# A change to a kernel

A Trainium2 kernel in Tile. Each change is traced through the code before it is run; then its result is given, and at the end why.

## The inputs

From the reference program:

~~~python
D_MODEL = 1024
BATCH = 1
SEQ = 2048
DEPTH = 1
GRID_W = 64
HEAD_DIM = 64
NA_HEADS = D_MODEL // 256
NA_WIDTH = NA_HEADS * HEAD_DIM
NA_KR_MAX = 8
NA_KC = 16
MLA_HEADS = D_MODEL // 128
MLA_NOPE = 64
MLA_ROPE = 32
MLA_V = 64
MLA_Q_RANK = 384
MLA_KV_RANK = 256
MLA_WIDTH = MLA_HEADS * MLA_V
ROPE_THETA = 10000.0
Q_BLOCK = 128
CONV_WIDTH = D_MODEL // 4
CONV_K = 3
D_MIX = NA_WIDTH + MLA_WIDTH + CONV_WIDTH
D_IN = 3 * NA_WIDTH + MLA_Q_RANK + MLA_KV_RANK + MLA_ROPE + 3 * CONV_WIDTH
OUT_GROUPS = D_MIX // HEAD_DIM
D_FF = -(-8 * D_MODEL // (3 * 256)) * 256
EPS = 1e-6
kernel_name = 'hybrid_na_mla_shortconv_encoder'
_drawn_inputs = setup_inputs
def setup_inputs(seed: int = 0) -> dict:
    key = jax.random.key(seed)
    ks = jax.random.split(key, 24)
    f32 = jnp.float32
    def dense(k, shape, fan_in, mult=1.0):
        return jax.random.normal(k, shape, f32) * (mult * fan_in ** -0.5)
    def gain(k, shape):
        return 1.0 + 0.05 * jax.random.normal(k, shape, f32)
    def small(k, shape, s):
        return s * jax.random.normal(k, shape, f32)
    L = DEPTH
    return {
        'x': jax.random.normal(ks[0], (BATCH, SEQ, D_MODEL), f32),
        'c': jax.random.normal(ks[1], (BATCH, D_MODEL), f32),
        'positions': jnp.broadcast_to(jnp.arange(SEQ, dtype=jnp.int32), (BATCH, SEQ)),
        'norm1_g': gain(ks[2], (L, D_MODEL)),
        'norm2_g': gain(ks[3], (L, D_MODEL)),
        'w_ada': dense(ks[4], (L, D_MODEL, 6 * D_MODEL), D_MODEL, 0.5),
        'b_ada': small(ks[5], (L, 6 * D_MODEL), 0.02),
        'w_in': dense(ks[6], (L, D_MODEL, D_IN), D_MODEL),
        'na_q_g': gain(ks[7], (L, HEAD_DIM)),
        'na_k_g': gain(ks[8], (L, HEAD_DIM)),
        'na_rpb': small(ks[9], (L, NA_HEADS, 2 * NA_KR_MAX - 1, 2 * NA_KC - 1), 0.05),
        'mla_q_a_g': gain(ks[10], (L, MLA_Q_RANK)),
        'mla_kv_a_g': gain(ks[11], (L, MLA_KV_RANK)),
        'mla_w_uq': dense(ks[12], (L, MLA_Q_RANK, MLA_HEADS * (MLA_NOPE + MLA_ROPE)), MLA_Q_RANK),
        'mla_w_ukv': dense(ks[13], (L, MLA_KV_RANK, MLA_HEADS * (MLA_NOPE + MLA_V)), MLA_KV_RANK),
        'mla_qn_g': gain(ks[14], (L, MLA_NOPE)),
        'mla_kn_g': gain(ks[15], (L, MLA_NOPE)),
        'mla_qr_g': gain(ks[16], (L, MLA_ROPE)),
        'mla_kr_g': gain(ks[17], (L, MLA_ROPE)),
        'conv_w': dense(ks[18], (L, CONV_K, CONV_WIDTH), CONV_K),
        'conv_b': small(ks[19], (L, CONV_WIDTH), 0.02),
        'out_norm_g': gain(ks[20], (L, D_MIX)),
        'w_out': dense(ks[21], (L, D_MIX, D_MODEL), D_MIX),
        'w_gu': dense(ks[22], (L, D_MODEL, 2 * D_FF), D_MODEL),
        'w_down': dense(ks[23], (L, D_FF, D_MODEL), D_FF),
    }
def setup_inputs(seed=0):
    import zlib
    import numpy as np
    out = dict(_drawn_inputs(seed))
    spreads = {}
    factors = {'norm1_g': 3.715,
     'norm2_g': 4.034,
     'na_q_g': 8.0,
     'na_k_g': 8.0,
     'na_rpb': 8.0,
     'mla_q_a_g': 8.0,
     'mla_kv_a_g': 5.076,
     'mla_qn_g': 8.0,
     'mla_kn_g': 8.0,
     'mla_qr_g': 8.0,
     'mla_kr_g': 8.0,
     'conv_b': 64.0,
     'out_norm_g': 4.079}
    for name, (base, spread) in spreads.items():
        noise = np.random.default_rng([zlib.crc32(name.encode()), seed]).standard_normal(out[name].shape)
        drawn = base * np.exp(spread * noise) if base else spread * noise
        out[name] = __import__('jax').numpy.asarray(drawn.astype(out[name].dtype))
    for name, factor in factors.items():
        out[name] = (out[name] * factor).astype(out[name].dtype)
    return out
~~~

## The kernel

This version passes the check below. Parts that the changes do not touch are left out, as marked.

~~~python
import math
from collections import deque
from contextlib import ExitStack
from functools import partial
import numpy as np
import concourse.bass as bass
import concourse.tile as tile
from concourse import mybir
from concourse.masks import make_identity
from concourse._compat import with_exitstack
F32 = mybir.dt.float32
F32R = mybir.dt.float32r
# ... lines 13 to 16 left out
AX = mybir.AxisListType
# ... lines 18 to 20 left out
P = 128
T = 2048
D = 1024
KD = D // P
CH = 512
NCH = T // CH
NTT = CH // P
HD = 64
NAH = 4
MH = 8
NOPE = 64
ROPE = 32
QKD = NOPE + ROPE
QR = 384
KVR = 256
FF = 2816
NFF = FF // P
EPS = 1e-6
GW = 64
# ... lines 40 to 55 left out
RWIN = [(0, 11), (4, 15), (12, 15), (20, 12)]
CWIN = [(0, 24), (8, 32), (24, 32), (40, 24)]
# ... lines 58 to 68 left out
def encoder_trunk(ctx: ExitStack, tc: tile.TileContext, x, cols, pos, inv, rg, ind, sel, b_ada, w_ada, w_adat, crow, w_in, w_conv3,
                  nbias, w_uq, w_ukv, w_out, w_gu, w_down, out, dbg=None):
    nc = tc.nc
    v, s, g, pe = nc.vector, nc.scalar, nc.gpsimd, nc.tensor
    dma = nc.sync.dma_start
    const = ctx.enter_context(tc.tile_pool(name="const", bufs=1))
    dram = ctx.enter_context(tc.tile_pool(name="dram", bufs=1, space=DRAM))
# ... lines 76 to 82 stand in the diff
    knh, knl = scratch([MH * NOPE, T], "knh"), scratch([MH * NOPE, T], "knl")
    krh, krl = scratch([ROPE + 1, T], "krh"), scratch([ROPE, T], "krl")
    vd = scratch([T, MH * HD], "vd")
    nqh, nql = scratch([NAH * HD, T], "nqh"), scratch([NAH * HD, T], "nql")
    nkhd, nkld = scratch([NAH * HD, T], "nkhd"), scratch([NAH * HD, T], "nkld")
    nvt = scratch([T, NAH * HD], "nvt")
    ident = const.tile([P, P], F32, name="ident")
    make_identity(nc, ident)
# ... lines 91 to 100 left out
    a2 = const.tile([P, KD], F32, name="a2")
    b2 = const.tile([P, KD], F32, name="b2")
    g1b = const.tile([P, D], F32, name="g1b")
    g2b = const.tile([P, D], F32, name="g2b")
# ... lines 105 to 108 left out
    def rstd(dst, ssq, n, inv_n):
        g.tensor_scalar(dst, ssq, inv_n, EPS, ALU.mult, ALU.add)
        g.tensor_tensor(out=dst, in0=dst, in1=mh[:, 0:1].broadcast_to([P, n]), op=ALU.pow)
    with ExitStack() as c1:
        mk = lambda name, bufs, **kw: c1.enter_context(tc.tile_pool(name=name, bufs=bufs, reuse_waits="tile", **kw))
# ... lines 114 to 119 left out
        small = mk("small", 4)
# ... lines 121 to 124 left out
        lat = mk("lat", 2)
        ev = mk("ev", 2)
# ... lines 127 to 131 left out
            return banks["tp"].tile([P, CH], F32, name="tp")
# ... lines 133 to 142 left out
        def ada_load(i, f, e):
            wt = ada.tile([P, D], F32, name="wt")
            r0 = (2 * i + e) * D + f * P
# ... lines 146 to 156 left out
        def ada_rows(dst, c0, j):
            js = slice(j * CH, (j + 1) * CH)
            st = {}
            def load(k0):
                if k0 == 0:
                    dma(dst[:, js], b_ada[:, c0 + j * CH:c0 + (j + 1) * CH].broadcast_to([P, CH]))
                    st["acc"] = adacc.tile([P, CH], F32, name="acc")
                acc = st["acc"]
                wt = ada.tile([P, 2, CH], F32, name="wt")
                dma(wt, w_ada[k0 * P:(k0 + 2) * P, c0 + j * CH:c0 + (j + 1) * CH].rearrange("(k p) n -> p k n", p=P))
                for k in range(2):
                    ck = cact[:, k0 + k:k0 + k + 1]
                    if k0 + k == 0:
                        v.tensor_scalar(acc, wt[:, k], ck, None, ALU.mult)
                    else:
                        v.scalar_tensor_tensor(acc, wt[:, k], ck, acc, ALU.mult, ALU.add)
            def put():
                ps = bank_tp()
                pe.matmul(ps, ones_f, st["acc"], start=True, stop=True)
                v.tensor_tensor(out=dst[:, js], in0=dst[:, js], in1=ps, op=ALU.add)
# ... lines 177 to 220 left out
        def split_w(raw, kk, n, eng=v):
# ... lines 222 to 229 left out
            raw = wr.tile([P, 2, CH], F32, name="raw")
# ... lines 231 to 234 left out
        stream, loaded, split, taken = [], [], [], [0]
# ... lines 236 to 238 left out
        def split_upto(n, eng=v):
# ... lines 240 to 249 left out
        side, slow, rare, ticks = deque(), deque(), deque(), [0]
# ... lines 251 to 278 left out
        def proj(hT, nk, n, before=None):
# ... lines 280 to 293 left out
        def split_scaled(tp, hi, lo, gcol, w=P):
# ... lines 295 to 299 left out
            xx = xp.tile([P, D], F32, name="xx")
# ... lines 301 to 310 left out
        def scale_x(xt, rx, c0=0, c1=D):
# ... lines 312 to 315 left out
        def modulate(tp, hT, f, eng, scalar=False):
            th = hp.tile([P, CH], F32R, name="hh")
            tl = hp.tile([P, CH], F32R, name="hl")
            s.activation(th, tp, AF.Identity, scale=a1[:, f:f + 1], bias=b1[:, f:f + 1])
            hf = junkp.tile([P, CH], F32, name="hf", bufs=2)
# ... lines 321 to 326 left out
        def p_cq(c, ps, then=None):
# ... lines 328 to 419 left out
                    tg = junkp.tile([P, CH], F32, name="hf", bufs=2)
# ... lines 421 to 455 left out
            gc = junkp.tile([P, CH], F32, name="hf", bufs=2)
            s.activation(gc, ps[2], AF.Copy)
            return gc
        def conv(c, j, ps, gc=None):
            tok0 = c * CH
            ut = cv.tile([P, CH + 4], F32, name="ut")
            gb = cv.tile([P, CH + 2], F32, name="gb")
# ... lines 463 to 566 left out
        for k0 in range(0, KD, 2):
# ... lines 568 to 586 left out
        with ExitStack() as c0:
            for name, n in (("tp", 1), ("mm", 7)):
                banks[name] = c0.enter_context(tc.tile_pool(name=name + "0", bufs=n, reuse_waits="tile", space=PSUM))
# ... lines 590 to 632 left out
        banks.update(tp=mk("ptp", 2, space=PSUM), mm=mk("pmm", 6, space=PSUM))
        rest = [lambda f=f, e=e: ada_cols(1, f, ada_load(1, f, e), e, a2, b2, C_N2)
                for f in range(KD) for e in range(2)]
        for d, c0 in ((g1b, 2 * D), (g2b, 5 * D)):
# ... lines 637 to 642 left out
        def drain():
            while side:
                tick()
        with tc.manual_schedule(engines={ET.PE, ET.SP}):
            for c in range(NCH):
# ... lines 648 to 654 left out
                drain()
# ... lines 656 to 664 left out
                drain()
# ... lines 666 to 669 left out
                drain()
# ... lines 671 to 673 left out
                drain()
# ... lines 675 to 693 left out
    mk4 = lambda name, bufs, **kw: c4.enter_context(tc.tile_pool(name=name, bufs=bufs, reuse_waits="tile", **kw))
    with ExitStack() as c3:
        mk3 = lambda name, bufs, **kw: c3.enter_context(tc.tile_pool(name=name, bufs=bufs, reuse_waits="tile", **kw))
# ... lines 697 to 703 left out
            kh = hd.tile([QKD + 1, T], F32R, name="kh")
# ... lines 705 to 722 left out
            ps = pmx.tile([P, 2, CH], F32, name="ps")
# ... lines 724 to 731 left out
        with ExitStack() as c2:
            mk = lambda name, bufs, **kw: c2.enter_context(tc.tile_pool(name=name, bufs=bufs, reuse_waits="tile", **kw))
# ... lines 734 to 751 left out
            def load_unit(r, cg):
# ... lines 753 to 759 left out
                rows = nvt.rearrange("(r q) d -> q r d", q=GW)[c0:c0 + wc]
# ... lines 761 to 771 left out
            def scores(r, cg, h):
                r0, nr = RWIN[r]
                c0, wc = CWIN[cg]
# ... lines 775 to 795 left out
                tp = pst.tile([P, CH], F32, name="tp")
# ... lines 797 to 820 left out
            units = [(r, cg, h) for r in range(4) for cg in range(4) for h in range(NAH)]
            prs, pts = {}, {}
            S1, S2 = 3, 5
            M0 = len(units) - 22
            NKA = (len(raws) - 18, len(raws) - 4)
            with tc.manual_schedule(engines={ET.SP}):
# ... lines 827 to 838 left out
                for i in range(len(units) + S2):
# ... lines 840 to 844 left out
                    if i < len(units):
                        r, cg, h = units[i]
# ... lines 847 to 853 left out
                        prs[i] = scores(*units[i])
                    if 0 <= i - S1 < len(units):
                        pts[i - S1] = flip(*units[i - S1], prs.pop(i - S1))
                    w = i - S2
                    if 0 <= w < len(units) and w % 2:
                        r, cg, h = units[w]
                        values(r, cg, h // 2, (pts.pop(w - 1), pts.pop(w)))
                hds.append(mk3("hdb", 1, side="right"))
                load_head(1)
        mk = mk3
        tTa = mk4("tTa", 1)
        small = mk4("small3", 4)
        t2 = mk4("t2", 6)
# ... lines 867 to 873 stand in the diff
        mo = mk("mo", 1)
        pmi = mk("pmi", 1, space=PSUM)
        pso = mk("pso", 1, space=PSUM)
        pst = mk("pst", 2, space=PSUM)
        def tmp(dt=F32):
            return t2.tile([P, CH], dt, name="t2")
        indf = sqp.tile([P, KD * 16], F32, name="indf")
        selr = sqp.tile([48, KD * P], F32R, name="selr")
        rhl = sqp.tile([48, CH], F32R, name="rhl")
        v.memset(rhl.bitcast(F32), 0.0)
        dma(indf, ind)
        for hf in range(2):
# ... lines 886 to 912 stand in the diff
            raws, sqs = {}, []
            order = (0, 1, 6, 7, 2, 3, 4, 5)
            def stats():
                for e in range(4):
                    f, sq = sqs.pop(0)
                    pe.matmul(st[e * 32:e * 32 + 16], indf[:, f * 16:(f + 1) * 16], sq, start=f in order[:4],
# ... lines 919 to 927 stand in the diff
                    g.tensor_tensor(out=sq, in0=raw, in1=raw, op=ALU.mult)
                else:
                    s.activation(sq, raw, AF.Square)
                sqs.append((f, sq))
                if i in (1, 3):
                    load(order[i + 3])
                if i % per == per - 1:
                    yield
                if i == 5:
                    stats()
            yield
            stats()
            yield
            v2 = tmp()
# ... lines 942 to 965 left out
        NP = T // P // 2
# ... lines 967 to 970 left out
        def put_max(u, m4):
            h, qc = u
            qh = heads[h][0]
            tp = pmi.tile([P, CH], F32, name="mi")
            pe.transpose(out=tp[:NTT, :P], in_=m4, identity=ident)
            mr = mxp.tile([NTT, P], F32R, name="mr")
            v.tensor_copy(mr, tp[:NTT, :P])
            dma(qh[QKD:QKD + 1, qc * CH:(qc + 1) * CH].bitcast(F32).rearrange("o (a b) -> o a b", a=NTT),
                mr.bitcast(F32))
        def pv(u, kp, tl):
            vt = heads[u[0]][4]
            for e in range(2):
                pe.matmul(tl["op"][e * HD:(e + 1) * HD], vt[:, 2 * kp + e], tl["p"][kp][:, e], start=kp == 0,
                          stop=kp == NP - 1, skip_group_check=True)
        def finish(u, tl):
            h, qc = u
# ... lines 987 to 994 stand in the diff
            if u == mla[-1] and stage < 3:
                pass
            elif u == mla[-1] and stage == 3:
                tl["sp"] = pmi.tile([P, CH], F32, name="mi")
                for e in range(2):
                    pe.matmul(tl["sp"][:1], ones_f[:, 0:1], acc[:, e], start=e == 0, stop=e == 1)
            elif stage == 0:
                g.tensor_tensor(out=acc[:, 0], in0=acc[:, 0], in1=acc[:, 1], op=ALU.add)
            elif stage == 1:
                tl["ah"] = mo.tile([P, CH], F32R, name="ah")
                s.activation(tl["ah"], acc[:, 0], AF.Copy)
            elif stage == 2:
                tl["al"] = mo.tile([P, CH], F32R, name="al")
                g.tensor_tensor(out=tl["al"], in0=acc[:, 0], in1=tl["ah"].bitcast(F32), op=ALU.subtract)
# ... lines 1009 to 1012 left out
            else:
                s2 = ms.tile([1, CH], F32, name="s2")
                s.activation(s2, tl["sp"][:1], AF.Square, scale=math.sqrt(EPS))
                dma(s2d[h:h + 1, qc * CH:(qc + 1) * CH], s2)
        def score(u, kp):
            h, qc = u
            qh, ql, kh, kl, _ = heads[h]
            qsl = slice(qc * CH, (qc + 1) * CH)
            st = pst.tile([P, 2, CH], F32, name="st")
            for e in range(2):
                ks = slice((2 * kp + e) * P, (2 * kp + e + 1) * P)
                pe.matmul(st[:, e], kh[:, ks], qh[:, qsl], start=True, stop=False)
                pe.matmul(st[:, e], kh[:QKD, ks], ql[:, qsl], start=False, stop=False)
                pe.matmul(st[:, e], kl[:, ks], qh[:QKD, qsl], start=False, stop=True)
            return st
        def weights(u, kp, st, tl):
            p = pw.tile([P, 2, CH], F32, name="p32")
            s.activation(p, st, AF.Exp, scale=SC)
            tl["p"][kp] = p
        def add_sums(kp, tl):
            acc, p = tl["acc"], tl["p"]
            if kp:
                a = p[0] if kp == 1 else acc
                g.tensor_tensor(out=acc[:, 0], in0=a[:, 0], in1=p[kp][:, 0], op=ALU.add)
                v.tensor_tensor(out=acc[:, 1], in0=a[:, 1], in1=p[kp][:, 1], op=ALU.add)
# ... lines 1038 to 1043 stand in the diff
            for n in range(0, nslots + 6, 2):
                ui, kp = n // NP, n % NP
                u = mla[ui] if n < nslots else None
                tail = ui >= len(mla) - 2
                prev = mla[ui - 1] if ui else None
                nxt = mla[ui + 2] if u and ui + 2 < len(mla) else None
                if u:
                    h, qc = u
                    if kp == 0:
                        state[u] = dict(p={}, op=None, acc=acp.tile([P, 2, CH], F32, name="acc"))
                        if nxt:
                            mxs[nxt] = new_max()
                    if kp == 4 and qc == 0 and 0 < h < MH - 1:
# ... lines 1057 to 1067 left out
                if n and n - 2 < nslots:
                    pu, pk = mla[(n - 2) // NP], (n - 2) % NP
                    ptl = state[pu]
# ... lines 1071 to 1076 left out
                if u:
                    if nxt:
                        max_step(*nxt, kp + 1, mxs[nxt])
                    add_sums(kp, tl)
                    weights(u, kp + 1, score(u, kp + 1), tl)
                    if kp == 0 and ui + 1 < len(mla) and mla[ui + 1] in mxs:
                        m4 = gather_max(mla[ui + 1])
# ... lines 1084 to 1089 stand in the diff
                            sums(prev, state[prev], stage)
                            if stage == 4:
                                del state[prev]
                if ui == len(mla) - 3 and kp == NP - 2:
                    mT = []
                    spare = pmx.tile([P, 2, CH], F32, name="ps")
                    nbank = iter(range(2 * KD))
                    side = mix_in(0, lambda n: tTa.tile([P, KD, CH], F32R, name=n), lambda: spare[:, next(nbank) % 2], mT, (v, g), 2, 1)
                    next(side)
# ... lines 1099 to 1109 stand in the diff
    xsp = mq("xs", 4)
    bankp = mk4("bank", 8, space=PSUM)
# ... lines 1112 to 1126 stand in the diff
        units.extend((len(stream) - 1, e) for e in range(n))
    def unit_split(raw, e):
        raw, kk = raw
        w = wsp.tile([P, 2, CH], F32R, name="whl")
# ... lines 1131 to 1145 stand in the diff
        r0, r1 = st["raw"]
        blocks = {"B11": r0[:, :, :P], "B12": r0[:, :, P:], "B21": r1[:, :, :P], "B22": r1[:, :, P:]}
        name = ORDER[e]
        def comb(out, a, b, op):
            t = t2.tile([P, KH, P], F32, name="t2")
            g.tensor_tensor(out=t, in0=a, in1=b, op=op)
            st[out] = t
        if name == "T2":
            comb("T1", blocks["B12"], blocks["B11"], ALU.subtract)
            comb("T2", blocks["B22"], st["T1"], ALU.subtract)
        elif name == "T3":
            comb("T3", blocks["B22"], blocks["B12"], ALU.subtract)
        elif name == "T4":
            comb("T4", blocks["B21"], st["T2"], ALU.subtract)
        src = blocks.get(name)
        if src is None:
            src = st[name]
        w = wsp.tile([P, 2, KH, P], F32R, name="whl")
# ... lines 1164 to 1187 stand in the diff
        i = taken[0]
        taken[0] += 1
        li = units[i][0]
        room = AHEAD
        j = li + 1
        while j < len(stream) and room >= stream[j][0]:
            room -= stream[j][0]
            j += 1
        while len(loaded) < min(j, len(stream)):
            loaded.append(stream[len(loaded)][1]())
        while len(done) < min(i + 4, len(units)):
            k, e = units[len(done)]
            if k >= len(loaded):
                break
            done.append(stream[k][2](loaded[k], e))
        return done[i]
    def step(side, n=1):
# ... lines 1205 to 1215 stand in the diff
            xs = []
# ... lines 1217 to 1225 stand in the diff
                    sl = slice(t * P, (t + 1) * P)
# ... lines 1227 to 1310 stand in the diff
        a = bank()
        prod(a, "A11", True)
        p1 = ev.tile([P, CH], F32, name="ev")
        s.activation(p1, a, AF.Copy)
        b = bank()
# ... lines 1316 to 1326 stand in the diff
        after(1, 1, u3)
# ... lines 1328 to 1337 stand in the diff
                gates[i, j] = ev.tile([P, CH], F32, name="ev")
            else:
                gates[i, j] = t
            s.activation(gates[i, j], t, AF.Silu)
        def up(i, j, t):
# ... lines 1343 to 1411 stand in the diff
def _bias_tables(rpb):
    rows = T // GW
    outs = []
    for rc in range(3):
        rgi = (0, 1, 3)[rc]
        for cc in range(3):
            cgi = (0, 1, 3)[cc]
            r0, nr = RWIN[rgi]
            c0, wc = CWIN[cgi]
            rq = np.arange(8)[:, None, None, None] + 8 * rgi
            cq = np.arange(16)[None, :, None, None] + 16 * cgi
            rk = np.arange(nr)[None, None, :, None] + r0
            ck = np.arange(wc)[None, None, None, :] + c0
# ... lines 1425 to 1432 left out
    return np.ascontiguousarray(np.concatenate(outs, axis=1))
# ... lines 1434 to 1439 left out
def _layout(i):
    z = {k: np.asarray(a) for k, a in i.items()}
    dup = lambda a: np.concatenate([a, a])
    rows = np.concatenate([
# ... lines 1444 to 1468 left out
def kernel(**inputs):
# ... lines 1470 to 1473 left out
    for name, a in _layout(inputs).items():
        a = np.ascontiguousarray(a)
        arrays[f"in_{name}"] = a
        args.append(nc.dram_tensor(f"in_{name}", a.shape, mybir.dt.from_np(a.dtype), kind="ExternalInput").ap())
# ... lines 1478 to 1482 left out
~~~

## The check

Each version is built for the chip and then run in the instruction-level simulator with its race detector on. The run must end, and the outputs must be finite and agree with the reference within bounds. A version can fail by a data race, a semaphore race, a deadlock, NaN or inf, wrong values, a read of memory that it has not written, or a refusal by the build. The simulator fills memory that was never written with NaN and refuses most reads of bytes that still belong to an earlier tile. Tile gives a tile its slot at its first write; tiles of one tag take their slots in the order in which the code first writes them, while other ready work may be reordered; a deadlock over slots is found when the kernel is built.

## Change 1, to the kernel above

~~~diff
--- before.py
+++ after.py
@@ -76,7 +76,7 @@
     def scratch(shape, name):
         return dram.tile(shape, F32, name=name)
     mixT = scratch([D, T], "mixT")
-    mixU = scratch([MH * HD, T], "mixU")
+    wdt = scratch([2 * FF, CH], "wdt")
     s2d = scratch([MH, T], "s2d")
     qnh, qnl = scratch([MH * NOPE, T], "qnh"), scratch([MH * NOPE, T], "qnl")
     qrh, qrl = scratch([MH * ROPE, T], "qrh"), scratch([MH * ROPE, T], "qrl")
@@ -867,7 +867,7 @@
         dwr = mk4("dwr", 4)
         c5 = ctx.enter_context(ExitStack())
         sqp = c5.enter_context(tc.tile_pool(name="sqp", bufs=1, reuse_waits="tile"))
-        xnp = c5.enter_context(tc.tile_pool(name="xnp", bufs=1, reuse_waits="tile"))
+        egp = c5.enter_context(tc.tile_pool(name="egp", bufs=2, reuse_waits="tile"))
         pw = mk("pw", 6)
         acp = mk("acp", 2)
         ms = mk("ms", 1)
@@ -886,27 +886,40 @@
             it = tmp()
             dma(it[:48], sel[:, hf * CH:(hf + 1) * CH])
             v.tensor_copy(selr[:, hf * CH:(hf + 1) * CH], it[:48])
-        def dw_load(w, gb, row0, n, half, k0):
-            hs = slice(half * CH, (half + 1) * CH)
+        def dw_load(w, row0, k0, n, c0):
             kk = min(2, n - k0)
             raw = dwr.tile([P, 2, CH], F32, name="draw")
-            dma(raw[:, :kk], w[row0 + k0 * P:row0 + (k0 + kk) * P, hs].rearrange("(k p) n -> p k n", p=P))
-            g.tensor_tensor(out=raw[:, :kk], in0=raw[:, :kk], in1=gb[:, None, hs].broadcast_to([P, kk, CH]),
-                            op=ALU.mult)
+            dma(raw[:, :kk], w[row0 + k0 * P:row0 + (k0 + kk) * P, c0:c0 + CH].rearrange("(k p) n -> p k n", p=P))
             return raw, kk
+        def wd_combos():
+            hr = FF // 2
+            wt = tTa.tile([P, KD, CH], F32, name="wt", tag="th")
+            blocks = lambda k: [wt[:, 4 * (k % 2) + e] for e in range(4)]
+            def load(k):
+                for e, t in enumerate(blocks(k)):
+                    r0 = (e // 2) * hr + k * P
+                    dma(t, w_down[r0:r0 + P, (e % 2) * CH:(e % 2 + 1) * CH])
+            load(0)
+            for k in range(NFF // 2):
+                yield
+                if k + 1 < NFF // 2:
+                    load(k + 1)
+                b11, b12, b21, b22 = blocks(k)
+                for i, (o, x0, x1) in enumerate(((b11, b12, b11), (b12, b22, b12), (b22, b22, b11), (b21, b21, b22))):
+                    yield
+                    g.tensor_tensor(out=o, in0=x0, in1=x1, op=ALU.subtract)
+                    r0 = (0, 2, 1, 3)[i] * hr + k * P
+                    dma(wdt[r0:r0 + P, :], o)
         def mix_in(c, pool, bank, res, adders, per, bper):
             csl = slice(c * CH, (c + 1) * CH)
             mh_, ml_ = pool("th"), pool("tl")
             e2 = sqp.tile([16, CH], F32, name="e2")
             g.memset(e2, EPS)
             dma(e2[4:12], s2d[:, csl])
-            lat = xnp.tile([P, NTT, CH], F32, name="xn")
             halves = lambda ap: ap.rearrange("(f p) n -> p f n", p=P)
             def load(f0):
                 f1 = f0 + 2
                 dma(mh_[:, f0:f1].bitcast(F32), halves(mixT[f0 * P:f1 * P, csl]))
-                if 2 <= f0 < 6:
-                    dma(lat[:, f0 - 2:f1 - 2], halves(mixU[(f0 - 2) * P:(f1 - 2) * P, csl]))
             load(0)
             load(6)
             st = bank()
@@ -919,9 +932,6 @@
                               stop=f in order[4:], skip_group_check=True)
             for i, f in enumerate(order):
                 raw = mh_[:, f].bitcast(F32)
-                if 2 <= f < 6:
-                    adders[f % 2].tensor_tensor(out=lat[:, f - 2], in0=raw, in1=lat[:, f - 2], op=ALU.add)
-                    raw = lat[:, f - 2]
                 raws[f] = raw
                 sq = tmp()
                 if c > 1:
@@ -987,8 +997,13 @@
             qsl = slice(qc * CH, (qc + 1) * CH)
             o = mo.tile([P, CH], F32, name="o", bufs=2)
             s.activation(o, tl["op"], AF.Copy)
-            dma(mixT[256 + h * HD:256 + (h + 1) * HD, qsl], o[:HD])
-            dma(mixU[h * HD:(h + 1) * HD, qsl], o[HD:])
+            tl["o"] = o, mo.tile([HD, CH], F32, name="o2")
+            dma(tl["o"][1], o[HD:])
+        def join(u, tl):
+            h, qc = u
+            o, o2 = tl["o"]
+            g.tensor_tensor(out=o2, in0=o2, in1=o[:HD], op=ALU.add)
+            dma(mixT[256 + h * HD:256 + (h + 1) * HD, qc * CH:(qc + 1) * CH], o2)
         def sums(u, tl, stage):
             h, qc = u
             acc = tl["acc"]
@@ -1038,6 +1053,7 @@
         for u in mla[:2]:
             put_max(u, gather_max(u))
         state = {}
+        combos = wd_combos()
         m4 = None
         nslots = len(mla) * NP
         with tc.manual_schedule(engines={ET.PE, ET.Activation, ET.DVE, ET.Pool}):
@@ -1084,6 +1100,10 @@
                     if kp == 2 and m4 is not None:
                         put_max(mla[ui + 1], m4)
                         m4 = None
+                if n >= 16 and n % 4 == 0:
+                    next(combos, None)
+                if prev and kp == 2:
+                    join(prev, state[prev])
                 if prev:
                     for stage, at in enumerate((0, 2, 2, 4, 4)):
                         if kp == at:
@@ -1099,11 +1119,12 @@
                 if tail and u:
                     next(side, None)
                 if ui == len(mla) - 1 and kp == 2 and u:
-                    pre = [dw_load(w_out, g1b, 0, KD, 0, k0) for k0 in (0, 2)]
+                    pre = [dw_load(w_out, 0, k0, KD, 0) for k0 in (0, 2)]
             for _ in side:
                 pass
     PAIRS = NCH // 2
     KH = KD // 2
+    NK = NFF // 2
     mq = lambda name, bufs, **kw: c4.enter_context(tc.tile_pool(name=name, bufs=bufs, reuse_waits="tile", side="right", **kw))
     blk = mq("blk", 1)
     wsp = mq("wsp", 6)
@@ -1112,15 +1133,9 @@
     bank = lambda: bankp.tile([P, CH], F32, name="bk")
     x1d = scratch([T, D], "x1d")
     h2d = scratch([D, T], "h2d")
-    actd = scratch([FF, T], "actd")
-    def split2(src, n=2):
-        out = []
-        for e in range(n):
-            w = wsp.tile([P, 2, CH], F32R, name="whl")
-            s.activation(w[:, 0], src[:, e], AF.Copy)
-            v.tensor_tensor(out=w[:, 1], in0=src[:, e], in1=w[:, 0].bitcast(F32), op=ALU.subtract)
-            out.append(w)
-        return out
+    actd = scratch([PAIRS * 7 * NK * P, CH], "actd")
+    ss2 = small.tile([P, 2 * NTT, 2], F32, name="ss2", bufs=1)
+    rs2 = small.tile([P, 2 * NTT], F32, name="rs2", bufs=1)
     stream, loaded, units, done = [], list(pre), [], []
     def item(raws, load, prep, n):
         stream.append((raws, load, prep))
@@ -1131,15 +1146,16 @@
         s.activation(w[:, 0], raw[:, e], AF.Copy)
         v.tensor_tensor(out=w[:, 1], in0=raw[:, e], in1=w[:, 0].bitcast(F32), op=ALU.subtract)
         return w
-    def rows_of(w, gb, row0, n, half):
-        for k0 in range(0, n, 2):
-            item(1, partial(dw_load, w, gb, row0, n, half, k0), unit_split, min(2, n - k0))
     ORDER = ("B11", "T2", "B21", "T3", "T1", "T4", "B22")
+    LEFT = ("A11", "S2", "A12", "S3", "S1", "A22", "S4")
     def gate_load(f, u):
         raws = []
         for kh in range(2):
             raw = dwr.tile([P, KH, 2 * P], F32, name="draw")
-            dma(raw, w_gu[kh * KH * P:(kh + 1) * KH * P, u * FF + f * P:u * FF + (f + 2) * P].rearrange("(k p) n -> p k n", p=P))
+            for j in range(2):
+                c0 = u * FF + (j * NK + f) * P
+                dma(raw[:, :, j * P:(j + 1) * P],
+                    w_gu[kh * KH * P:(kh + 1) * KH * P, c0:c0 + P].rearrange("(k p) n -> p k n", p=P))
             raws.append(raw)
         return {"raw": raws}
     def gate_prep(st, e):
@@ -1164,24 +1180,26 @@
         s.activation(w[:, 0], src, AF.Copy)
         v.tensor_tensor(out=w[:, 1], in0=src, in1=w[:, 0].bitcast(F32), op=ALU.subtract)
         return w
-    def act_load(ff, c):
-        raw = dwr.tile([P, 2, CH], F32, name="draw")
-        dma(raw, actd[ff * P:(ff + 2) * P, c * CH:(c + 1) * CH].rearrange("(k p) n -> p k n", p=P))
-        return raw, 2
+    def down_rows(name):
+        if name[0] == "B":
+            return w_down, (int(name[1]) - 1) * NK * P, (int(name[2]) - 1) * CH
+        return wdt, (int(name[1]) - 1) * NK * P, 0
+    act_row = lambda p, op: (p * 7 + LEFT.index(op)) * NK * P
     for c in range(NCH):
         for half in range(2):
-            rows_of(w_out, g1b, 0, KD, half)
+            for k0 in range(0, KD, 2):
+                item(1, partial(dw_load, w_out, 0, k0, KD, half * CH), unit_split, 2)
     for p in range(PAIRS):
-        for f in range(0, NFF, 2):
+        for f in range(NK):
             for u in range(2):
                 item(2, partial(gate_load, f, u), gate_prep, 7)
-        for c in (2 * p, 2 * p + 1):
-            for half in range(2):
-                for ff in range(0, NFF, 2):
-                    item(1, partial(dw_load, w_down, g2b, ff * P, 2, half, 0), unit_split, 0)
-                    item(1, partial(act_load, ff, c), unit_split, 0)
-                    i = len(stream)
-                    units.extend((i - 2 + k, e) for e in range(2) for k in range(2))
+        for op, name in zip(LEFT, ORDER):
+            w, r0, c0 = down_rows(name)
+            for k0 in range(0, NK, 2):
+                item(1, partial(dw_load, actd, act_row(p, op), k0, NK, 0), unit_split, 0)
+                item(1, partial(dw_load, w, r0, k0, NK, c0), unit_split, 0)
+                i = len(stream)
+                units.extend((i - 2 + k, e) for e in range(min(2, NK - k0)) for k in range(2))
     taken = [0]
     AHEAD = 3
     def unit_next():
@@ -1205,11 +1223,21 @@
         for _ in range(n):
             for gen in side:
                 next(gen, None)
+    def drain(side):
+        for gen in side:
+            for _ in gen:
+                pass
     def three(ps, th, tl, wh, wl, first, last):
         pe.matmul(ps, th, wh, start=first, stop=False, skip_group_check=True)
         pe.matmul(ps, th, wl, start=False, stop=False, skip_group_check=True)
         pe.matmul(ps, tl, wh, start=False, stop=last, skip_group_check=True)
-    def out_proj(c, lhs, side):
+    pending = []
+    def stores():
+        while pending:
+            dma(*pending.pop(0))
+    def tokens(c, t):
+        return slice(c * CH + t * P, c * CH + (t + 1) * P)
+    def out_proj(c, lhs, side, x1=None):
         for half in range(2):
             hs = slice(half * CH, (half + 1) * CH)
             ps = [bank() for _ in range(NTT)]
@@ -1217,9 +1245,11 @@
             for k in range(KD):
                 w = unit_next()
                 if k == 2:
+                    stores()
+                if k == 3:
                     for t in range(NTT):
-                        xx = xsp.tile([P, CH], F32, name="xs")
-                        dma(xx, x[c * CH + t * P:c * CH + (t + 1) * P, hs])
+                        xx = xsp.tile([P, CH], F32, name="xs") if x1 is None else x1[:, t, hs]
+                        dma(xx, x[tokens(c, t), hs])
                         xs.append(xx)
                 th, tl = lhs[k]
                 for t in range(NTT):
@@ -1227,84 +1257,138 @@
                     three(ps[t], th[:, sl], tl[:, sl], w[:, 0], w[:, 1], k == 0, k == KD - 1)
                 step(side)
             for t in range(NTT):
-                v.tensor_tensor(out=xs[t], in0=xs[t], in1=ps[t], op=ALU.add)
-            for t in range(NTT):
-                dma(x1d[c * CH + t * P:c * CH + (t + 1) * P, hs], xs[t])
-        for gen in side:
-            for _ in gen:
-                pass
-    def norm2(c, name):
-        yield
-        yield
-        x1 = blk.tile([P, NTT, D], F32, name=name)
-        for t in range(NTT):
-            dma(x1[:, t], x1d[c * CH + t * P:c * CH + (t + 1) * P, :])
+                eg = egp.tile([P, CH], F32, name="eg")
+                v.tensor_tensor(out=eg, in0=ps[t], in1=g1b[:, hs], op=ALU.mult)
+                g.tensor_tensor(out=xs[t], in0=xs[t], in1=eg, op=ALU.add)
+                if x1 is None:
+                    s.activation(eg, xs[t], AF.Square, accum_out=ss2[:, (c - 2) * NTT + t, half:half + 1])
+                pending.append((x1d[tokens(c, t), hs], xs[t]))
+        drain(side)
+    def norm2(x1, h):
         yield
         ss = small.tile([P, NTT, 2], F32, name="ss3")
-        for hf in range(2):
-            for t in range(NTT):
+        for t in range(NTT):
+            for hf in range(2):
                 s.activation(tmp(), x1[:, t, hf * CH:(hf + 1) * CH], AF.Square, accum_out=ss[:, t, hf:hf + 1])
+            if t % 2:
+                yield
         s1 = small.tile([P, NTT], F32, name="s13")
         v.reduce_sum(s1, ss, axis=AX.X)
         rs = small.tile([P, NTT], F32, name="rs3")
         rstd(rs, s1, NTT, 1.0 / D)
+        yield
         for t in range(NTT):
             v.tensor_scalar(x1[:, t], x1[:, t], rs[:, t:t + 1], None, ALU.mult)
         yield
         yield
-        yield
-        hs = []
         for f in range(KD):
             yield
             tp = bank()
             for t in range(NTT):
                 pe.transpose(out=tp[:, t * P:(t + 1) * P], in_=x1[:, t, f * P:(f + 1) * P], identity=ident)
-            h = tmp()
-            s.activation(h, tp, AF.Identity, scale=a2[:, f:f + 1], bias=b2[:, f:f + 1])
-            hs.append(h)
-            if f % 2:
-                for e in range(2):
-                    dma(h2d[(f - 1 + e) * P:(f + e) * P, c * CH:(c + 1) * CH], hs[f - 1 + e])
-    PLACE = {"A11": "th", "S2": "tl", "A12": "q0", "S3": "q1", "S1": "q2", "A22": "m0", "S4": "m1"}
-    spare = [t2]
-    def block_load(p, i, j, k):
-        a = spare[0].tile([P, CH], F32, name="t2" if spare[0] is t2 else "ev")
-        f, c = j * KH + k, 2 * p + i
-        dma(a, h2d[f * P:(f + 1) * P, c * CH:(c + 1) * CH])
-        return a
+            s.activation(h[:, f], tp, AF.Identity, scale=a2[:, f:f + 1], bias=b2[:, f:f + 1])
+    def norm2_later():
+        s1 = small.tile([P, 2 * NTT], F32, name="s12", bufs=1)
+        v.reduce_sum(s1, ss2, axis=AX.X)
+        rstd(rs2, s1, 2 * NTT, 1.0 / D)
+        for i in range(2 * NTT):
+            for half in range(2):
+                xa = n2.tile([P, CH], F32, name="n2")
+                dma(xa, x1d[tokens(2, i), half * CH:(half + 1) * CH])
+                yield
+                v.tensor_scalar(xa, xa, rs2[:, i:i + 1], None, ALU.mult)
+                yield
+                tp = bank()
+                for j in range(KH):
+                    pe.transpose(out=tp[:, j * P:(j + 1) * P], in_=xa[:, j * P:(j + 1) * P], identity=ident)
+                h = n2.tile([P, KH, P], F32, name="n2")
+                for j in range(KH):
+                    f = half * KH + j
+                    s.activation(h[:, j], tp[:, j * P:(j + 1) * P], AF.Identity, scale=a2[:, f:f + 1], bias=b2[:, f:f + 1])
+                pending.append((h2d[half * CH:(half + 1) * CH, tokens(2, i)].rearrange("(j p) n -> p j n", p=P), h))
+                yield
+    PLACE = {"A11": "th", "S2": "tl", "A12": "q1", "S3": "m0", "S1": "m1", "A22": "q0", "S4": "q2"}
+    def block(name):
+        return blk.tile([P, KD, CH], F32, name=name)
+    def hi_lo(S, op):
+        if op not in S:
+            name = PLACE[op]
+            S[op] = (tTa if name in ("th", "tl") else blk).tile([P, 2, KH, CH], F32R, name=name)
+        return S[op]
     def put(S, op, k, src):
-        if op not in S:
-            pool = tTa if PLACE[op] in ("th", "tl") else blk
-            S[op] = pool.tile([P, 2, KH, CH], F32R, name=PLACE[op])
-        s.activation(S[op][:, 0, k], src, AF.Copy)
-        v.tensor_tensor(out=S[op][:, 1, k], in0=src, in1=S[op][:, 0, k].bitcast(F32), op=ALU.subtract)
-    def operands_early(p, S):
+        d = hi_lo(S, op)
+        s.activation(d[:, 0, k], src, AF.Copy)
+        v.tensor_tensor(out=d[:, 1, k], in0=src, in1=d[:, 0, k].bitcast(F32), op=ALU.subtract)
+    def first_early(S, h0, h1):
         for k in range(KH):
-            a11, a12 = block_load(p, 0, 0, k), block_load(p, 0, 1, k)
-            a21, a22 = block_load(p, 1, 0, k), block_load(p, 1, 1, k)
+            put(S, "A11", k, h0[:, k])
+            put(S, "A12", k, h0[:, KH + k])
+            yield
+            t = tmp()
+            g.tensor_tensor(out=t, in0=h1[:, k], in1=h1[:, KH + k], op=ALU.add)
+            g.tensor_tensor(out=t, in0=t, in1=h0[:, k], op=ALU.subtract)
+            put(S, "S2", k, t)
+            yield
+    def first_late(S, h0, h1):
+        for k in range(KH):
+            t = tmp()
+            g.tensor_tensor(out=t, in0=h0[:, k], in1=h1[:, k], op=ALU.subtract)
+            put(S, "S3", k, t)
+        for k in range(KH):
+            t = tmp()
+            g.tensor_tensor(out=t, in0=h1[:, k], in1=h1[:, KH + k], op=ALU.add)
+            put(S, "S1", k, t)
+        a22, s4 = [], []
+        for k in range(KH):
+            t = xsp.tile([P, CH], F32, name="xs")
+            v.tensor_copy(t, h1[:, KH + k])
+            a22.append(t)
+        s2 = hi_lo(S, "S2").bitcast(F32)
+        for k in range(KH):
+            t = ev.tile([P, CH], F32, name="ev")
+            g.tensor_tensor(out=t, in0=h0[:, KH + k], in1=s2[:, 0, k], op=ALU.subtract)
+            g.tensor_tensor(out=t, in0=t, in1=s2[:, 1, k], op=ALU.subtract)
+            s4.append(t)
+        for k in range(KH):
+            put(S, "A22", k, a22[k])
+        for k in range(KH):
+            put(S, "S4", k, s4[k])
+    def operands(p, S):
+        for k in range(KH):
+            a = []
+            for i in range(2):
+                for j in range(2):
+                    t = tmp()
+                    f, c = j * KH + k, 2 * p + i
+                    dma(t, h2d[f * P:(f + 1) * P, c * CH:(c + 1) * CH])
+                    a.append(t)
+            a11, a12, a21, a22 = a
+            for _ in range(4):
+                yield
             put(S, "A11", k, a11)
             put(S, "A12", k, a12)
+            yield
+            put(S, "A22", k, a22)
             g.tensor_tensor(out=a22, in0=a21, in1=a22, op=ALU.add)
+            yield
             put(S, "S1", k, a22)
-            s2 = spare[0].tile([P, CH], F32, name="t2" if p == 0 else "ev")
-            g.tensor_tensor(out=s2, in0=a22, in1=a11, op=ALU.subtract)
-            put(S, "S2", k, s2)
             g.tensor_tensor(out=a21, in0=a11, in1=a21, op=ALU.subtract)
+            yield
             put(S, "S3", k, a21)
+            g.tensor_tensor(out=a22, in0=a22, in1=a11, op=ALU.subtract)
             yield
-    def operands_late(p, S):
-        for k in range(KH):
-            a22, a12 = block_load(p, 1, 1, k), block_load(p, 0, 1, k)
-            put(S, "A22", k, a22)
-            for e in range(2):
-                g.tensor_tensor(out=a12, in0=a12, in1=S["S2"][:, e, k].bitcast(F32), op=ALU.subtract)
+            put(S, "S2", k, a22)
+            g.tensor_tensor(out=a12, in0=a12, in1=a22, op=ALU.subtract)
+            yield
             put(S, "S4", k, a12)
-    def gate_set(S, after):
+            for _ in range(4):
+                yield
+    def gate_set(S, after, side):
         def prod(ps, op, first):
             w = unit_next()
+            d = hi_lo(S, op)
             for k in range(KH):
-                ks = slice(k * P, (k + 1) * P)
-                th, tl = S[op][:, 0, k], S[op][:, 1, k]
+                th, tl = d[:, 0, k], d[:, 1, k]
                 pe.matmul(ps, w[:, 0, k], th, start=first and k == 0, stop=False, skip_group_check=True)
                 pe.matmul(ps, w[:, 0, k], tl, start=False, stop=False, skip_group_check=True)
                 pe.matmul(ps, w[:, 1, k], th, start=False, stop=k == KH - 1, skip_group_check=True)
@@ -1316,11 +1400,13 @@
         prod(b, "S2", True)
         u2 = ev.tile([P, CH], F32, name="ev")
         v.tensor_tensor(out=u2, in0=p1, in1=b, op=ALU.add)
+        step(side)
         prod(a, "A12", False)
         after(0, 0, a)
         prod(b, "S3", False)
         u3 = ev.tile([P, CH], F32, name="ev")
         v.tensor_tensor(out=u3, in0=p1, in1=b, op=ALU.add)
+        step(side)
         c = bank()
         prod(c, "S1", True)
         v.tensor_tensor(out=u3, in0=u3, in1=c, op=ALU.add)
@@ -1328,10 +1414,11 @@
         prod(b, "A22", False)
         v.tensor_tensor(out=p1, in0=p1, in1=b, op=ALU.add)
         after(1, 0, p1)
+        step(side)
         prod(c, "S4", False)
         v.tensor_tensor(out=u2, in0=u2, in1=c, op=ALU.add)
         after(0, 1, u2)
-    def gate_up(p, f, S):
+    def gate_up(p, f, S, side):
         gates, outs = {}, {}
         def gate(i, j, t):
             if (i, j) == (0, 0):
@@ -1343,69 +1430,111 @@
             sg = gates[i, j]
             (v if (i, j) == (0, 0) else g).tensor_tensor(out=sg, in0=sg, in1=t, op=ALU.mult)
             outs[i, j] = sg
-        gate_set(S, gate)
+        gate_set(S, gate, side)
         stores()
-        gate_set(S, up)
-        for (i, j), t in outs.items():
-            rows, csl = slice((f + j) * P, (f + j + 1) * P), slice((2 * p + i) * CH, (2 * p + i + 1) * CH)
-            pending.append((actd[rows, csl], t))
-    pending = []
-    def stores():
-        while pending:
-            dma(*pending.pop(0))
-    def down(c, half, side, n_side=1):
-        hs = slice(half * CH, (half + 1) * CH)
-        ps = [bank() for _ in range(NTT)]
+        gate_set(S, up, side)
+        a11, a12, a21, a22 = outs[0, 0], outs[0, 1], outs[1, 0], outs[1, 1]
+        def out(op, t):
+            r0 = act_row(p, op) + f * P
+            pending.append((actd[r0:r0 + P, :], t))
+        def comb(op, x0, x1, kind, eng):
+            t = xsp.tile([P, CH], F32, name="xs")
+            eng.tensor_tensor(out=t, in0=x0, in1=x1, op=kind)
+            out(op, t)
+            return t
+        out("A11", a11)
+        out("A22", a22)
+        comb("S3", a11, a21, ALU.subtract, v)
+        t = comb("S1", a21, a22, ALU.add, g)
+        t = comb("S2", t, a11, ALU.subtract, v)
+        out("A12", a12)
+        comb("S4", a12, t, ALU.subtract, v)
+    def down(p, side):
+        pool = {n: [dnp.tile([P, CH], F32, name=f"{n}{t}") for t in range(NTT)] for n in ("p1", "u2", "u3")}
+        p1, u2, u3 = pool["p1"], pool["u2"], pool["u3"]
+        four = lambda: [bank() for _ in range(NTT)]
         xs = []
-        for f0 in range(0, NFF, 2):
-            for e in range(2):
-                w, a = unit_next(), unit_next()
+        def prod(ps, first, at=None):
+            for k in range(NK):
+                a, w = unit_next(), unit_next()
                 for t in range(NTT):
                     sl = slice(t * P, (t + 1) * P)
-                    three(ps[t], a[:, 0, sl], a[:, 1, sl], w[:, 0], w[:, 1], f0 + e == 0, f0 + e == NFF - 1)
-                step(side, n_side)
-            if f0 == 0:
-                stores()
-            if f0 == NFF - 6:
-                for t in range(NTT):
-                    xx = ev.tile([P, CH], F32, name="ev")
-                    dma(xx, x1d[c * CH + t * P:c * CH + (t + 1) * P, hs])
-                    xs.append(xx)
+                    three(ps[t], a[:, 0, sl], a[:, 1, sl], w[:, 0], w[:, 1], first and k == 0, k == NK - 1)
+                if k == 4:
+                    stores()
+                if k == 7 and at:
+                    i, j = at
+                    for t in range(NTT):
+                        xx = xsp.tile([P, CH], F32, name="xs")
+                        dma(xx, x1d[tokens(2 * p + i, t), j * CH:(j + 1) * CH])
+                        xs.append(xx)
+                step(side)
+        def add(dst, x0, ps):
+            for t in range(NTT):
+                v.tensor_tensor(out=dst[t], in0=x0[t], in1=ps[t], op=ALU.add)
+        def put_out(i, j, src):
+            gb = g2b[:, j * CH:(j + 1) * CH]
+            for t in range(NTT):
+                e = u3[t] if src is a else src[t]
+                v.tensor_tensor(out=e, in0=src[t], in1=gb, op=ALU.mult)
+                xx = xs.pop(0)
+                g.tensor_tensor(out=xx, in0=xx, in1=e, op=ALU.add)
+                pending.append((out[tokens(2 * p + i, t), j * CH:(j + 1) * CH], xx))
+        a = four()
+        prod(a, True)
         for t in range(NTT):
-            v.tensor_tensor(out=xs[t], in0=xs[t], in1=ps[t], op=ALU.add)
-            pending.append((out[c * CH + t * P:c * CH + (t + 1) * P, hs], xs[t]))
+            s.activation(p1[t], a[t], AF.Copy)
+        b = four()
+        prod(b, True)
+        add(u2, p1, b)
+        prod(a, False, (0, 0))
+        put_out(0, 0, a)
+        prod(b, False)
+        add(u3, p1, b)
+        c = four()
+        prod(c, True, (1, 1))
+        add(u3, u3, c)
+        put_out(1, 1, u3)
+        prod(b, False, (1, 0))
+        add(p1, p1, b)
+        put_out(1, 0, p1)
+        prod(c, False, (0, 1))
+        add(u2, u2, c)
+        put_out(0, 1, u2)
+        drain(side)
     with tc.manual_schedule(engines={ET.PE, ET.SP}):
         mTs = {0: mT}
         def mix(c):
             mTs[c] = []
-            alloc = lambda n: (tTa if c % 2 == 0 else blk).tile([P, KD, CH], F32R, name=(n if c % 2 == 0 else "m" + "hl".index(n[1]).__str__()))
+            alloc = lambda n: (tTa if c % 2 == 0 else blk).tile([P, KD, CH], F32R, name=n if c % 2 == 0 else f"m{'hl'.index(n[1])}")
             return mix_in(c, alloc, bank, mTs[c], (v, g), 2, 2)
         S = {}
-        out_proj(0, mTs[0], [mix(1)])
-        out_proj(1, mTs[1], [mix(2), norm2(0, "q0")])
-        out_proj(2, mTs[2], [mix(3), norm2(1, "q1")])
-        out_proj(3, mTs[3], [operands_early(0, S)])
+        x1a = block("q0").rearrange("p (t h) n -> p t (h n)", h=2)
+        out_proj(0, mTs[0], [mix(1)], x1a)
+        x1b = block("q1").rearrange("p (t h) n -> p t (h n)", h=2)
+        h0 = block("q2")
+        out_proj(1, mTs[1], [norm2(x1a, h0), mix(2)], x1b)
+        h1 = block("q0")
+        out_proj(2, mTs[2], [norm2(x1b, h1), mix(3)])
+        out_proj(3, mTs[3], [first_early(S, h0, h1)])
         c5.close()
-        ev = mk4("ev", 12)
-        spare[0] = ev
         for p in range(PAIRS):
-            operands_late(p, S)
-            for f in range(0, NFF, 2):
-                gate_up(p, f, S)
-            last = p == PAIRS - 1
-            if not last:
+            with ExitStack() as cg:
+                ev = cg.enter_context(tc.tile_pool(name=f"ev{p}", bufs=10, reuse_waits="tile"))
+                side = []
+                if p == 0:
+                    n2 = cg.enter_context(tc.tile_pool(name="n2", bufs=2, reuse_waits="tile"))
+                    side = [norm2_later()]
+                    first_late(S, h0, h1)
+                for f in range(NK):
+                    gate_up(p, f, S, side)
+                drain(side)
+            with ExitStack() as cd:
+                dnp = cd.enter_context(tc.tile_pool(name=f"dn{p}", bufs=1, reuse_waits="tile"))
+                last = p == PAIRS - 1
                 S = {}
-                side = [norm2(2 * p + 2, "m0"), norm2(2 * p + 3, "m1")]
-                down(2 * p, 0, side[:1])
-                down(2 * p, 1, side[1:])
-                side = [operands_early(p + 1, S)]
-                down(2 * p + 1, 0, side)
-                down(2 * p + 1, 1, [])
-            else:
-                for c in (2 * p, 2 * p + 1):
-                    for half in range(2):
-                        down(c, half, [])
-        stores()
+                down(p, [] if last else [operands(p + 1, S)])
+                stores()
     if dbg:
         for name, ap in dbg.items():
             dma(ap, {"mixT": mixT, "s2d": s2d}[name])
~~~

### Trace

1. Hunks in the diff's order.
   - Scratch: `mixU` goes, `wdt` [5632, 512] comes.
   - Pools: `xnp` (1 × 8 KiB) becomes `egp` (2 × 2 KiB).
   - `dw_load` loses its gain multiply. `wd_combos` uses `tTa` under tag `th`. `mix_in` loses `lat`.
   - `finish` moves the upper half by DMA to `o2`, and `join` adds the halves.
   - The loop gains `next(combos)` and `join`; `pre` gets new arguments.
   - `actd` becomes 14 blocks of 1408 rows; `ss2` and `rs2` are new.
   - `gate_load` pairs columns f and 11+f. The stream carries Winograd `down` items.
   - `out_proj` scales by `g1b` on output, defers stores, and may fill `x1`.
   - `norm2`, `norm2_later`, `first_early`, `first_late` and `operands` are new or rewritten; `gate_set` takes side work; `down` is seven products.
   - The driver opens `ev{p}` and `dn{p}` per pair, and `n2` only for p == 0.

2. Does `wt` hold the one `th` slot when `mix_in(0)` needs it? The generator has 11 × (1+4) = 55 yields, so call 56 ends it. Calls come at n = 16, 20, ...; call 56 is n = 236. The mix starts at `ui == len(mla) - 3`, kp 6, n = 29·8+6 = 238. The last access to `wt` is traced one trip earlier, so the slot frees.

3. Values of `wdt`. For k = 0: b11 = B12−B11 = T1 at row 0; b12 = B22−B12 = T3 at 2·hr; b22 = B22−b11 = T2 at 1·hr; b21 = B21−T2 = T4 at 3·hr. `down_rows` reads (digit−1)·NK·P, and NK·P = 1408 = hr. At k = 10 the last row is 3·1408+1408 = 5632, in bounds. Half-buffers alternate by k%2, and load(k+1) overwrites planes whose stores are already traced, so the tracked hazard orders them.

4. `join`. The DMA brings partitions 64–127 of `o` to 0–63, so GpSimd adds SBUF operands on equal partitions. The call of `finish` is in left-out lines. For u = mla[28] the join is n = 234 and stage 4 writes `s2d` at n = 236, both before 238. The last join is n = 258, kp 2, with `prev` = mla[31]. `del state[prev]` is at kp 4, later. The single `o2` is released by the `mixT` store before the next unit's DMA.

5. `mix_in`: rows for f = 2..5 now come from `mixT` alone, already summed, and `load` writes every `mh_` plane pair. Lines 942–965 are left out; the printed part treats these f like 0, 1, 6, 7.

6. `out_proj`. DVE reads one PSUM operand and `g1b`, while GpSimd adds `eg` in SBUF, legal since GpSimd has no PSUM access. Does in-place normalising of `x1a` corrupt stored `x1d`? Half 1's stores flush in out_proj(1) at k = 2. The generator's steps are: k = 0 bare yield, k = 1 and 2 squares, k = 3 rstd, k = 4 `v.tensor_scalar(x1...)`. The stores come first. For c = 2, 3 the xs stores flush at k = 2 and xs is reallocated at k = 3. `ss2` row (3−2)·4+3 = 7 fits.

7. Slots of `blk`: x1a q0, x1b q1, h0 q2, h1 q0 after x1a's transposes. A12 takes q1 after out_proj(2) drains; A11 and S2 take th and tl after c = 2's mix is consumed; S3 and S1 take m0 and m1 after out_proj(3). A22 needs q0, so h1 is first copied to `xs`; S4 needs q2 and is parked in `ev`. Sources are read before their slot is reused.

8. Can those xs copies deadlock? out_proj(3) leaves four xs tiles pending, and `stores()` comes only after `gate_set(S, gate, side)`, whose sixth product needs A22. SP before that point holds loads for gate items 0 and 1 and xa0. With `AHEAD = 3` and cost 2, li = item 0 loads only item 1; its two `draw` slots come from split w_out items. None waits on the A22 product, so SP reaches the stores, xs frees and PE continues. DVE and Activation are not in manual order, so the waiting copy need not head their queues.

9. `n2`, two slots. Six steps per f. h0 is pended at step 3 and flushed; h1 at step 6; xa2 at step 7 takes xa1's slot; h2 at step 9 needs h1's store, which is in the f = 1 `stores()`. No SP entry between needs h2, and xa3 comes at step 10. The pattern repeats; 48 steps fit in 66. Reads of c = 3 start at step 13, f = 2, after its stores at f = 0. The final h store flushes at f = 8, before `operands(1)` reads `h2d`.

10. `ev` with 10 slots: four old outputs plus four of set 1 make 8; after the stores set 2 adds 3. At f = 0 the four S4 tiles replace the old outputs. `xs`: four combos per f, flushed mid next f.

11. `down`. LEFT and ORDER pair A11·B11, S2·T2, A12·B21, S3·T3, S1·T1, A22·T4, S4·B22. Sums: a = C11; u3 = M1+M6+M7+M5 = C22; p1+b = C21 with T4 = B21−T2; u2+c = C12. That is correct. Banks: a 4 + b 4 = 8, and c waits for `put_out(0, 0, a)`, traced earlier. The reopened banks use `first` False with bits still set, so they accumulate, as the Trainium skill's PSUM page states for matmuls without the first flag. Tail k0 = 10 gives kk = 1 and one unit each.

12. Is row block 10 of A11 read before its store? It is stream offset 10 of the product. At k = 4 the right unit has offset 5 and loads to offset 8 (rows 8, 9). Offset 10 needs li = 7, k = 6, and `stores()` is at k = 4. Earlier rows were stored before.

13. Pool closing: f = 10's pending stores read `ev` tiles after `cg` closes, while `dnp` takes that space. The first write to it is `s.activation(p1[t], a[t], AF.Copy)` after k = 10, and the stores are traced at k = 4. A release depends on all accessors and slots are given at first write, so the DMA reads precede it. Whether the builder objects to the late access is not shown.

14. `operands`: 13 yields × 4 = 52 of 77 steps. Each `put` precedes the in-place overwrite, and S4 = a12 − S2 holds. Four t2 tiles of six, with no wait on later PE work. Space: ev 20 + n2 4 = 24 KiB, `dn` 24 KiB, equal to the old ev of 24; the `small` additions are tiny.

15. Forecast: no fault found. The riskiest new access is the deferred read of closed `ev{p}` tiles, closed by `if k == 4: stores()` standing before the first write of `p1`. Residual doubt is the builder's treatment of that closed pool. A pass is expected.

Verdict before the run: it passes the check (chance of passing: 71 in 100).

### Result

The version passed the check. It also gave the right result on a Trainium2 chip.

## Why change 1 passed

A near version deadlocked:

~~~text
DeadlockException: Deadlock detected!
Tile xs_14942 (needed by I-14943, InstDMACopy from kernel.py::1250) is waiting for a slot of tag 'xs' (without tag= or offset=, a tile's tag is its name) of pool 'xs' (bufs=4); all of that tag's slots are held by xs_14709, xs_14711, xs_14713, xs_14715.
Tile eg_15154 (needed by I-15155, InstTensorTensor from kernel.py::1261) is waiting for a slot of tag 'eg' (without tag= or offset=, a tile's tag is its name) of pool 'egp' (bufs=2); all of that tag's slots are held by eg_15146, eg_15150.
If the tiles on a line above must be live at the same time, raise bufs= for their tag or give some of them another tag.
[cut]
~~~

From that version to this one (the hunks that bear on the fault; 4 others are left out):

~~~diff
--- before.py
+++ after.py
@@ -1245,5 +1245,7 @@
             for k in range(KD):
                 w = unit_next()
-                if k == 1:
+                if k == 2:
+                    stores()
+                if k == 3:
                     for t in range(NTT):
                         xx = xsp.tile([P, CH], F32, name="xs") if x1 is None else x1[:, t, hs]
@@ -1254,6 +1256,4 @@
                     sl = slice(t * P, (t + 1) * P)
                     three(ps[t], th[:, sl], tl[:, sl], w[:, 0], w[:, 1], k == 0, k == KD - 1)
-                if k == 4:
-                    stores()
                 step(side)
             for t in range(NTT):
~~~

It could most easily have broken in the recycling of the four `xs` slots in `out_proj`. SP is under `manual_schedule`, so its DMAs keep code order, and a deferred store placed behind a load that needs its slot can never run. Here `if k == 2: stores()` precedes `if k == 3:`, where the next `xs` tiles are first written by `dma(xx, x[tokens(c, t), hs])`.

The near version loaded at `k == 1` and stored at `k == 4`. Its message shows an `InstDMACopy` waiting for tag `xs`, with all four slots held. The holders are likely the tiles of the preceding half, with half 1 of `out_proj(2)` the first place, since for c = 0 and 1 `x1` replaces `xs`. The wait for `eg` likely follows: the two held `eg` tiles wait for adds into `xs` tiles whose load is blocked.

The earlier passing kernel loaded at `k == 2`, and it issued its `x1d` stores at the end of each half, before the next load.

The deciding rule comes from code and message together: on a manually ordered queue, the DMA that frees a slot must stand before the DMA that needs it. The near build gave no program. The four other hunks between the two versions are not printed; the printed part of the message names only `xs` and `eg`, at lines of `out_proj`.

The trace in hindsight. Step 6 decided it: stores "flush at k = 2 and xs is reallocated at k = 3"; step 8 asks the deadlock question for `first_late`. Step 9 is false in "Reads of c = 3 start at step 13, f = 2": `tokens(2, i)` reaches c = 3 at i = 4, the ninth tile, at three steps each, so step 25, f = 4; still after the stores at f = 0. The other recounts hold: call 56 at n = 236, 48 of 66 steps, 52 of 77, 24 KiB. Steps 4 and 5 rested partly on left-out lines (the call of `finish`, lines 942–965). The pass settles step 13's doubt about stores from the closed `ev{p}` pool and step 5's about the unseen mix lines.

To carry over. When stores are deferred into a pending list on a manually ordered DMA queue, check that the flush stands before the first later DMA that needs a slot those stores free, in every half and at each transition to the next phase.
